# A change to a kernel

A Trainium2 kernel in Tile. Each change is traced through the code before it is run; then its result is given, and at the end why.

## The inputs

From the reference program:

~~~python
D_MODEL = 2048
BATCH = 1
SEQ = 256
DEPTH = 2
CHUNK = 64
N_MIXERS = 2
EPS = 1e-6
GLA_HEADS = 4
GLA_DK = D_MODEL // 2
GLA_DV = D_MODEL
GLA_DK_HEAD = GLA_DK // GLA_HEADS
GLA_DV_HEAD = GLA_DV // GLA_HEADS
GLA_GATE_RANK = 16
GLA_TAU = 16.0
GLA_IN = 2 * GLA_DK + 2 * GLA_DV + GLA_GATE_RANK
SGU_WIDTH = D_MODEL
SGU_BLOCK = 128
SGU_GROUPS = 8
SGU_GROUP_DIM = SGU_WIDTH // SGU_GROUPS
SGU_IN = 3 * SGU_WIDTH
N_GLA_LAYERS = (DEPTH + 1) // 2
N_SGU_LAYERS = DEPTH // 2
kernel_name = "hybrid_gla_sgu_sandwich_trunk"
_drawn_inputs = setup_inputs
def setup_inputs(seed: int = 0) -> dict:
    key = jax.random.key(seed)
    ks = jax.random.split(key, 15)
    f32 = jnp.float32
    nrm = lambda k, shape, scale: jax.random.normal(k, shape, f32) * scale
    return {
        "x": nrm(ks[0], (BATCH, SEQ, D_MODEL), 1.0),
        "norm_pre": 1.0 + nrm(ks[1], (DEPTH, D_MODEL), 0.02),
        "norm_post": 1.0 + nrm(ks[2], (DEPTH, D_MODEL), 0.02),
        "gla_w_in": nrm(ks[3], (N_GLA_LAYERS, D_MODEL, GLA_IN), D_MODEL ** -0.5),
        "gla_w_gate2": nrm(ks[4], (N_GLA_LAYERS, GLA_GATE_RANK, GLA_DK), GLA_GATE_RANK ** -0.5),
        "gla_b_gate": nrm(ks[5], (N_GLA_LAYERS, GLA_DK), 0.1),
        "gla_o_gain": 1.0 + nrm(ks[6], (N_GLA_LAYERS, GLA_DV), 0.02),
        "gla_w_out": nrm(ks[7], (N_GLA_LAYERS, GLA_DV, D_MODEL), GLA_DV ** -0.5),
        "sgu_w_in": nrm(ks[8], (N_SGU_LAYERS, D_MODEL, SGU_IN), D_MODEL ** -0.5),
        "sgu_ln_gain": 1.0 + nrm(ks[9], (N_SGU_LAYERS, SGU_WIDTH), 0.02),
        "sgu_ln_bias": nrm(ks[10], (N_SGU_LAYERS, SGU_WIDTH), 0.02),
        "sgu_w_spatial": nrm(ks[11], (N_SGU_LAYERS, SGU_GROUPS, SGU_BLOCK, SGU_BLOCK), SGU_BLOCK ** -0.5),
        "sgu_b_spatial": 1.0 + nrm(ks[12], (N_SGU_LAYERS, SGU_GROUPS, SGU_BLOCK), 0.1),
        "sgu_w_out": nrm(ks[13], (N_SGU_LAYERS, SGU_WIDTH, D_MODEL), SGU_WIDTH ** -0.5),
    }
def setup_inputs(seed=0):
    import zlib
    import numpy as np
    out = dict(_drawn_inputs(seed))
    spreads = {}
    factors = {}
    for name, (base, spread) in spreads.items():
        noise = np.random.default_rng([zlib.crc32(name.encode()), seed]).standard_normal(out[name].shape)
        drawn = base * np.exp(spread * noise) if base else spread * noise
        out[name] = __import__('jax').numpy.asarray(drawn.astype(out[name].dtype))
    for name, factor in factors.items():
        out[name] = (out[name] * factor).astype(out[name].dtype)
    return out
~~~

## The kernel

This version passes the check below. Lines that stand in the diff are not repeated here, as marked.

~~~python
from contextlib import ExitStack
import concourse.bass as bass
import concourse.tile as tile
from concourse import mybir
from concourse.masks import make_identity
from concourse._compat import with_exitstack
F32 = mybir.dt.float32
F32R = mybir.dt.float32r
BF16 = mybir.dt.bfloat16
AF = mybir.ActivationFunctionType
ALU = mybir.AluOpType
PSUM = bass.MemoryType.PSUM
P = 128
EPS = 1e-6
CHUNK = 64
HEADS = 4
# ... lines 17 to 22 stand in the diff
    tc: tile.TileContext,
    x: bass.AP,
    norm_pre: bass.AP,
    norm_post: bass.AP,
    gla_w_in: bass.AP,
    gla_w_gate2: bass.AP,
    gla_b_gate: bass.AP,
    gla_o_gain: bass.AP,
    gla_w_out: bass.AP,
    sgu_w_in: bass.AP,
    sgu_ln_gain: bass.AP,
    sgu_ln_bias: bass.AP,
    sgu_w_spatial: bass.AP,
    sgu_b_spatial: bass.AP,
    sgu_w_out: bass.AP,
    out: bass.AP,
):
    nc = tc.nc
    D = x.shape[2]
    KT = D // P
    NT = x.shape[1] // P
    DK = D // 2
    NJ = DK // P
    JH = NJ // HEADS
    DV = D // HEADS
# ... lines 48 to 74 stand in the diff
    ident = const.tile([P, P], F32, name="ident")
    make_identity(nc, ident)
    mhalf = const.tile([P, 1], F32, name="mhalf")
    nc.gpsimd.memset(mhalf, -0.5)
# ... lines 79 to 429 stand in the diff
]
_OUTS = [((1, 256, 2048), "float32")]
def kernel(**inputs):
    import numpy as _np
    import concourse.bacc as _bacc
    import concourse.tile as _tile
    from concourse import mybir as _mybir
    from concourse.bass_utils import run_bass_kernel_spmd as _run
    nc = _bacc.Bacc("TRN2", target_bir_lowering=False, num_devices=1)
    arrays, args = {}, []
    for name in _INS:
        a = _np.ascontiguousarray(inputs[name])
        arrays[f"in_{name}_dram"] = a
        args.append(nc.dram_tensor(f"in_{name}_dram", a.shape, _mybir.dt.from_np(a.dtype), kind="ExternalInput").ap())
    for i, (shape, dtype) in enumerate(_OUTS):
        dt = _mybir.dt.from_np(_np.dtype(dtype))
        args.append(nc.dram_tensor(f"out_{i}_dram", shape, dt, kind="ExternalOutput").ap())
    with _tile.TileContext(nc) as tc:
        trunk(tc, *args)
    r = _run(nc, [arrays], core_ids=[0])
    got = tuple(r.results[0][f"out_{i}_dram"] for i in range(len(_OUTS)))
    return got[0]
~~~

## The check

Each version is built for the chip and then run in the instruction-level simulator with its race detector on. The run must end, and the outputs must be finite and agree with the reference within bounds. A version can fail by a data race, a semaphore race, a deadlock, NaN or inf, wrong values, a read of memory that it has not written, or a refusal by the build. The simulator fills memory that was never written with NaN and refuses most reads of bytes that still belong to an earlier tile. Tile gives a tile its slot at its first write; tiles of one tag take their slots in the order in which the code first writes them, while other ready work may be reordered; a deadlock over slots is found when the kernel is built.

## Change 1, to the kernel above

~~~diff
--- before.py
+++ after.py
@@ -17,6 +17,12 @@
 RANK = 16
 TAU = 16.0
 GROUPS = 8
+KC = 2
+LAG = 4
+AHEAD = 2
+SLOTS = 23
+RAWS = 4
+SPLITS = 6
 @with_exitstack
 def trunk(
     ctx: ExitStack,
@@ -48,27 +54,118 @@
     GD = D // GROUPS
     xf = x[0]
     of = out[0]
+    C = CHUNK
+    S4 = [P, 4, NT * P]
     const = ctx.enter_context(tc.tile_pool(name="const", bufs=1))
-    big = ctx.enter_context(tc.tile_pool(name="big", bufs=6))
-    mid = ctx.enter_context(tc.tile_pool(name="mid", bufs=1))
-    wraw = ctx.enter_context(tc.tile_pool(name="wraw", bufs=3))
-    wsp = ctx.enter_context(tc.tile_pool(name="wsp", bufs=2))
-    work = ctx.enter_context(tc.tile_pool(name="work", bufs=2))
+    slots = ctx.enter_context(tc.tile_pool(name="slots", bufs=SLOTS))
+    wraw = ctx.enter_context(tc.tile_pool(name="wraw", bufs=RAWS))
+    wsp = ctx.enter_context(tc.tile_pool(name="wsp", bufs=SPLITS))
+    gains = ctx.enter_context(tc.tile_pool(name="gains", bufs=3))
+    work = ctx.enter_context(tc.tile_pool(name="work", bufs=3))
     stat = ctx.enter_context(tc.tile_pool(name="stat", bufs=1))
     acc = ctx.enter_context(tc.tile_pool(name="acc", bufs=4, space=PSUM))
     tps = ctx.enter_context(tc.tile_pool(name="tps", bufs=2, space=PSUM))
     aux = ctx.enter_context(tc.tile_pool(name="aux", bufs=2, space=PSUM))
     def small(name, n=1):
         return stat.tile([P, n], F32, name=name, tag=name)
+    def slot(shape, dtype, name):
+        return slots.tile(shape, dtype, name=name, tag="slot")
+    def w512(name, dtype=F32):
+        return work.tile([P, 512], dtype, name=name, tag="w512")
+    def load_split(parts, c):
+        w = sum(n for _, _, n in parts)
+        raw = wraw.tile([P, KC, w], F32, name="raw", tag="raw")
+        at = 0
+        for src, c0, n in parts:
+            nc.sync.dma_start(
+                raw[:, :, at : at + n],
+                src[c * KC * P : (c + 1) * KC * P, c0 : c0 + n].rearrange("(a p) n -> p a n", p=P),
+            )
+            at += n
+        hi = wsp.tile([P, KC, w], F32R, name="whi", tag="whi")
+        lo = wsp.tile([P, KC, w], F32R, name="wlo", tag="wlo")
+        nc.scalar.copy(hi, raw)
+        nc.vector.tensor_tensor(lo, raw, hi.bitcast(F32), op=ALU.subtract)
+        return hi, lo
+    NS = KT // KC
+    def run(groups):
+        split = {}
+        ps = {}
+        steps = [(g, c) for g in range(len(groups)) for c in range(NS)]
+        def fetch(i):
+            if i < len(steps) and i not in split:
+                g, c = steps[i]
+                split[i] = load_split(groups[g]["parts"], c)
+        def part(i, t):
+            g, c = steps[i]
+            grp = groups[g]
+            w = sum(n for _, _, n in grp["parts"])
+            if c == 0:
+                ps[g, t] = acc.tile([P, 512], F32, name="acc", tag="acc")
+            pt = ps[g, t][:, :w]
+            ah, al = grp["lhs"]()
+            sl = slice(t * P, (t + 1) * P)
+            wh, wl = split[i]
+            for k in range(KC):
+                kt = c * KC + k
+                xh, xl = ah[kt // 4][:, kt % 4, sl], al[kt // 4][:, kt % 4, sl]
+                nc.tensor.matmul(pt, xh, wh[:, k, :], start=kt == 0, stop=False)
+                nc.tensor.matmul(pt, xh, wl[:, k, :], start=False, stop=False)
+                nc.tensor.matmul(pt, xl, wh[:, k, :], start=False, stop=kt == KT - 1)
+            if c == NS - 1:
+                grp["done"](t, pt)
+        for i in range(len(steps) + LAG):
+            for d in range(AHEAD + 1):
+                fetch(i + d)
+            if i < len(steps):
+                part(i, 0)
+            if i >= LAG:
+                part(i - LAG, 1)
+    def split_T(dst, t, c, tp):
+        ah, al = dst
+        sl = slice(t * P, (t + 1) * P)
+        nc.scalar.copy(ah[c][:, :, sl], tp)
+        nc.vector.tensor_tensor(al[c][:, :, sl], tp, ah[c][:, :, sl].bitcast(F32), op=ALU.subtract)
+    def transpose4(src):
+        tp = tps.tile([P, 4, P], F32, name="tp", tag="tp")
+        for k in range(4):
+            nc.tensor.transpose(tp[:, k, :], src[:, k * P : (k + 1) * P], ident)
+        return tp
+    def new_T(name):
+        return (
+            [slot(S4, F32R, f"{name}h{c}") for c in range(4)],
+            [slot(S4, F32R, f"{name}l{c}") for c in range(4)],
+        )
+    def rstd(sumsq, n, name):
+        ms = small(name + "_ms")
+        nc.vector.tensor_scalar(ms, sumsq, 1.0 / n, EPS, op0=ALU.mult, op1=ALU.add)
+        r = small(name)
+        nc.gpsimd.tensor_tensor(r, ms, mhalf, op=ALU.pow)
+        return r
+    def sumsq(src, dst):
+        sq = work.tile([P, 512], BF16, name="sq", tag="sq", bufs=2)
+        nc.scalar.activation(sq[:, : src.shape[1]], src, AF.Square, accum_out=dst)
+    def row_rstd(src, name):
+        ss = small(name + "_ss", 4)
+        for c in range(4):
+            sumsq(src[:, c * 512 : (c + 1) * 512], ss[:, c : c + 1])
+        s1 = small(name + "_s1")
+        nc.vector.reduce_sum(s1, ss, axis=mybir.AxisListType.X)
+        return rstd(s1, D, name)
+    def bcast(vecs, c):
+        g = gains.tile([P, 2, 512], F32, name="gb", tag="gb")
+        for i, v in enumerate(vecs):
+            nc.gpsimd.dma_start(
+                g[:, i, :], v[c * 512 : (c + 1) * 512].unsqueeze(0).to_broadcast([P, 512])
+            )
+        return g
     xs = [const.tile([P, D], F32, name=f"x{t}", tag=f"x{t}") for t in range(NT)]
-    vec = const.tile([56, P], F32, name="vec")
+    vec = const.tile([24, P], F32, name="vec")
     nc.scalar.dma_start(vec[0:16], norm_pre[0].rearrange("(a p) -> a p", p=P))
-    nc.scalar.dma_start(vec[16:32], norm_pre[1].rearrange("(a p) -> a p", p=P))
-    nc.scalar.dma_start(vec[32:48], gla_o_gain[0].rearrange("(a p) -> a p", p=P))
-    nc.scalar.dma_start(vec[48:56], sgu_b_spatial[0])
-    for t in range(NT):
-        for c in range(4):
-            nc.sync.dma_start(
+    nc.scalar.dma_start(vec[16:24], sgu_b_spatial[0])
+    for c in range(4):
+        for t in range(NT):
+            nc.scalar.dma_start(
                 xs[t][:, c * 512 : (c + 1) * 512],
                 xf[t * P : (t + 1) * P, c * 512 : (c + 1) * 512],
             )
@@ -79,351 +176,359 @@
     U = const.tile([P, P + 2], F32, name="U")
     nc.gpsimd.memset(U, 0.0)
     for c in range(2):
-        r = slice(c * CHUNK, (c + 1) * CHUNK)
-        nc.gpsimd.memset(U[r, c * CHUNK : (c + 1) * CHUNK], 1.0 / TAU)
+        r = slice(c * C, (c + 1) * C)
+        nc.gpsimd.memset(U[r, r], 1.0 / TAU)
         nc.gpsimd.affine_select(
-            out=U[r, c * CHUNK : (c + 1) * CHUNK],
-            in_=U[r, c * CHUNK : (c + 1) * CHUNK],
-            pattern=[[-1, CHUNK]],
-            compare_op=ALU.is_gt,
-            fill=0.0,
-            base=0,
-            channel_multiplier=1,
+            out=U[r, r], in_=U[r, r], pattern=[[-1, C]], compare_op=ALU.is_gt,
+            fill=0.0, base=0, channel_multiplier=1,
         )
         nc.gpsimd.memset(U[r, P + c : P + c + 1], 1.0 / TAU)
-    wg2 = mid.tile([RANK + 1, DK], F32, name="wg2", tag="m4")
-    nc.scalar.dma_start(wg2[0:RANK], gla_w_gate2[0])
-    nc.scalar.dma_start(wg2[RANK : RANK + 1], gla_b_gate)
     vps = tps.tile([P, 512], F32, name="vps", tag="tp")
-    nc.tensor.transpose(vps[:, 0:56], vec, ident[0:56, 0:56])
-    vecT = const.tile([P, 56], F32, name="vecT")
-    nc.vector.tensor_copy(vecT, vps[:, 0:56])
-    gpre = [vecT[:, 0:16], vecT[:, 16:32]]
-    gout = vecT[:, 32:48]
-    bsp = vecT[:, 48:56]
-    def load_split(parts, kt0, nkt):
-        w = sum(n for _, _, n in parts)
-        raw = wraw.tile([P, nkt, w], F32, name="raw", tag="raw")
-        at = 0
-        for src, c0, n in parts:
-            nc.sync.dma_start(
-                raw[:, :, at : at + n],
-                src[kt0 * P : (kt0 + nkt) * P, c0 : c0 + n].rearrange(
-                    "(a p) n -> p a n", p=P
-                ),
-            )
-            at += n
-        hi = wsp.tile([P, nkt, w], F32R, name="whi", tag="whi")
-        lo = wsp.tile([P, nkt, w], F32R, name="wlo", tag="wlo")
-        nc.scalar.copy(hi, raw)
-        nc.vector.tensor_tensor(lo, raw, hi.bitcast(F32), op=ALU.subtract)
-        return hi, lo
-    def mm3(ps, ah, al, k, t, wh, wl, first, last):
-        sl = slice(t * P, (t + 1) * P)
-        nc.tensor.matmul(ps, ah[:, k, sl], wh, start=first, stop=False)
-        nc.tensor.matmul(ps, ah[:, k, sl], wl, start=False, stop=False)
-        nc.tensor.matmul(ps, al[:, k, sl], wh, start=False, stop=last)
-    KC = 4
-    def project(ah, al, parts):
-        w = sum(n for _, _, n in parts)
-        ps = [acc.tile([P, 512], F32, name="acc", tag="acc") for _ in range(NT)]
-        for c in range(KT // KC):
-            hi, lo = load_split(parts, c * KC, KC)
-            for k in range(KC):
-                kt = c * KC + k
-                for t in range(NT):
-                    mm3(ps[t][:, :w], ah, al, kt, t, hi[:, k, :], lo[:, k, :], kt == 0, kt == KT - 1)
-        return [p[:, :w] for p in ps]
-    def to_T(src, t, c, gain, ah, al):
-        ps = tps.tile([P, 4, P], F32, name="tp", tag="tp")
-        for k in range(4):
-            nc.tensor.transpose(ps[:, k, :], src[:, k * P : (k + 1) * P], ident)
-        sl = slice(t * P, (t + 1) * P)
-        ks = slice(c * 4, (c + 1) * 4)
-        if gain is not None:
-            tmp = work.tile([P, 4, P], F32, name="ttmp", tag="og", bufs=3)
+    nc.tensor.transpose(vps[:, 0:24], vec, ident[0:24, 0:24])
+    vecT = const.tile([P, 24], F32, name="vecT")
+    nc.vector.tensor_copy(vecT, vps[:, 0:24])
+    gpre0 = vecT[:, 0:16]
+    bsp = vecT[:, 16:24]
+    hT = new_T("hT")
+    for c in range(4):
+        for t in range(NT):
+            tp = transpose4(xs[t][:, c * 512 : (c + 1) * 512])
+            tmp = work.tile([P, 4, P], F32, name="ttmp", tag="w512")
             nc.vector.tensor_tensor(
-                tmp, ps, gain[:, ks].unsqueeze(2).to_broadcast([P, 4, P]), op=ALU.mult
-            )
-        else:
-            tmp = ps
-        nc.scalar.copy(ah[:, ks, sl], tmp)
-        nc.vector.tensor_tensor(al[:, ks, sl], tmp, ah[:, ks, sl].bitcast(F32), op=ALU.subtract)
-    def rstd(sumsq, n, name):
-        ms = small(name + "_ms")
-        nc.vector.tensor_scalar(ms, sumsq, 1.0 / n, EPS, op0=ALU.mult, op1=ALU.add)
-        r = small(name)
-        nc.gpsimd.tensor_tensor(r, ms, mhalf, op=ALU.pow)
-        return r
-    def row_rstd(src, name):
-        ss = small(name + "_ss")
-        sq = work.tile([P, D], BF16, name="sq", tag="sq", bufs=1)
-        nc.scalar.activation(sq, src, AF.Square, accum_out=ss)
-        return rstd(ss, D, name)
-    def new_T(name):
-        return (
-            big.tile([P, KT, NT * P], F32R, name=name + "h", tag="big"),
-            big.tile([P, KT, NT * P], F32R, name=name + "l", tag="big"),
-        )
-    hT = new_T("hT")
-    for t in range(NT):
-        for c in range(4):
-            to_T(xs[t][:, c * 512 : (c + 1) * 512], t, c, gpre[0], *hT)
+                tmp, tp, gpre0[:, c * 4 : c * 4 + 4].unsqueeze(2).to_broadcast([P, 4, P]), op=ALU.mult
+            )
+            split_T(hT, t, c, tmp)
     r0 = [row_rstd(xs[t], f"r0{t}") for t in range(NT)]
     W = gla_w_in[0]
     q0, k0, v0, g0, l0 = 0, DK, 2 * DK, 2 * DK + D, 2 * DK + 2 * D
-    qk = big.tile([P, 2, NT, DK], F32, name="qk", tag="big")
-    glr = [small(f"glr{t}", RANK) for t in range(NT)]
-    cols = [(0, 344), (344, 344), (688, 336)]
-    for i, (c0, n) in enumerate(cols):
-        parts = [(W, k0 + c0, n)] + ([(W, l0, RANK)] if i == 2 else [])
-        ps = project(*hT, parts)
-        for t in range(NT):
-            nc.vector.tensor_scalar(qk[:, 1, t, c0 : c0 + n], ps[t][:, :n], r0[t], None, op0=ALU.mult)
-            if i == 2:
-                nc.vector.tensor_scalar(glr[t], ps[t][:, n:], r0[t], None, op0=ALU.mult)
-    glrT = const.tile([RANK + 1, NT * P], F32, name="glrT")
-    nc.gpsimd.memset(glrT, 1.0)
-    gp = tps.tile([P, 512], F32, name="gp", tag="tp")
+    groups = []
+    def tok(name):
+        return [slot([P, NT, 512], F32, f"{name}{i}") for i in range(2)]
+    q, k, la, ek, kd, k2, qT = ([None] * 2 for _ in range(7))
+    st = {}
+    def q_done(i):
+        def f(t, ps):
+            if t == 0:
+                q[i] = slot([P, NT, 512], F32, f"q{i}")
+            nc.vector.tensor_scalar(
+                q[i][:, t, :], ps, r0[t], float((DK // HEADS) ** -0.5), op0=ALU.mult, op1=ALU.mult
+            )
+        return f
+    for i in range(2):
+        groups.append(dict(parts=[(W, q0 + i * 512, 512)], lhs=lambda: hT, done=q_done(i)))
+    wgr = slot([P, DK], F32, "wgr")
+    nc.gpsimd.memset(wgr, 0.0)
+    for b in range(4):
+        nc.gpsimd.dma_start(wgr[b * 32 : b * 32 + RANK], gla_w_gate2[0])
+        nc.gpsimd.dma_start(wgr[b * 32 + RANK : b * 32 + RANK + 1], gla_b_gate)
+    wg = slot([P, DK], F32R, "wg")
+    nc.scalar.copy(wg, wgr)
+    for b in (1, 3):
+        bs = slice(b * 32, b * 32 + 32)
+        nc.vector.tensor_tensor(wg[bs], wgr[bs], wg[bs].bitcast(F32), op=ALU.subtract)
+    G = [const.tile([P, 4, 32], F32, name=f"G{t}", tag=f"G{t}") for t in range(NT)]
+    GT = const.tile([P, NT * P], F32R, name="GT")
     for t in range(NT):
-        nc.tensor.transpose(gp[0:RANK, t * P : (t + 1) * P], glr[t], ident)
-    nc.vector.tensor_copy(glrT[0:RANK], gp[0:RANK, : NT * P])
-    gates = big.tile([P, 2, NT, DK], F32, name="gates", tag="big")
-    la = gates[:, 0]
-    ek = gates[:, 1].rearrange("p t (j s) -> p (t j s)", s=P).rearrange("p (j s) -> p j s", s=NT * P)
-    for t in range(NT):
-        for c in range(DK // 512):
+        nc.gpsimd.memset(G[t], 0.0)
+        nc.gpsimd.memset(G[t][:, 0:2, RANK : RANK + 1], 1.0)
+    eS = small("eS", NJ * 4).rearrange("p (j c) -> p j c", c=4)
+    dE = small("dE", NJ * 4).rearrange("p (j c) -> p j c", c=4)
+    dX = small("dX", NJ * 2).rearrange("p (j c) -> p j c", c=2)
+    def gates(t, ps):
+        ghi = small(f"ghi{t}", RANK)
+        gf = small(f"gf{t}", RANK)
+        nc.vector.tensor_scalar(gf, ps, r0[t], None, op0=ALU.mult)
+        ghr = stat.tile([P, RANK], F32R, name=f"ghr{t}", tag=f"ghr{t}")
+        nc.vector.tensor_copy(ghr, gf)
+        nc.vector.tensor_copy(G[t][:, 0, 0:RANK], ghr.bitcast(F32))
+        nc.vector.tensor_copy(G[t][:, 1, 0:RANK], ghr.bitcast(F32))
+        for b in (2, 3):
+            nc.vector.tensor_tensor(G[t][:, b, 0:RANK], gf, ghr.bitcast(F32), op=ALU.subtract)
+        gp = aux.tile([P, 512], F32, name="gp", tag="aux")
+        nc.tensor.transpose(gp[:, 0:P], G[t].rearrange("p b n -> p (b n)"), ident)
+        nc.vector.tensor_copy(GT[:, t * P : (t + 1) * P], gp[:, 0:P])
+        for c in range(2):
+            if t == 0:
+                la[c] = slot([P, NT, 512], F32, f"la{c}")
+                ek[c] = slot(S4, F32, f"ek{c}")
             zp = aux.tile([P, 512], F32, name="zp", tag="aux")
             nc.tensor.matmul(
-                zp, glrT[:, t * P : (t + 1) * P], wg2[:, c * 512 : (c + 1) * 512], start=True, stop=True
-            )
-            za = work.tile([P, 512], F32, name="za", tag="w512", bufs=3)
+                zp, GT[:, t * P : (t + 1) * P], wg[:, c * 512 : (c + 1) * 512], start=True, stop=True
+            )
+            za = w512("za")
             nc.scalar.activation(za, zp, AF.Abs)
             nc.scalar.activation(za, za, AF.Exp, scale=-1.0)
             nc.scalar.activation(za, za, AF.Ln, bias=1.0)
-            nc.vector.scalar_tensor_tensor(
-                la[:, t, c * 512 : (c + 1) * 512], zp, 0.0, za, op0=ALU.min, op1=ALU.subtract
-            )
-    ep = aux.tile([P, NJ, 2 * NT], F32, name="ep", tag="aux")
-    for t in range(NT):
-        for jj in range(NJ // 4):
-            sp = tps.tile([P, 4, P], F32, name="sp", tag="tp")
-            for j4 in range(4):
-                j = jj * 4 + j4
-                lhs = la[:, t, j * P : (j + 1) * P]
-                nc.tensor.matmul(sp[:, j4, :], lhs, U[:, 0:P], start=True, stop=True)
-                nc.tensor.matmul(ep[:, j, 2 * t : 2 * t + 2], lhs, U[:, P : P + 2], start=True, stop=True)
-            nc.scalar.activation(ek[:, jj * 4 : jj * 4 + 4, t * P : (t + 1) * P], sp, AF.Exp)
-    dE = small("dE", NJ * 4).rearrange("p (j c) -> p j c", c=4)
-    dS = small("dS", NJ)
-    dX = small("dX", NJ * 2).rearrange("p (j c) -> p j c", c=2)
-    nc.scalar.activation(dE, ep, AF.Exp)
-    eS = small("eS", NJ * 4).rearrange("p (j c) -> p j c", c=4)
-    nc.vector.tensor_copy(eS, ep)
-    nc.vector.tensor_tensor(dS, eS[:, :, 2], eS[:, :, 3], op=ALU.add)
-    nc.scalar.activation(dX[:, :, 1], dS, AF.Exp)
-    nc.vector.tensor_copy(dX[:, :, 0], dE[:, :, 2])
-    for i in range(2):
-        ps = project(*hT, [(W, q0 + i * 512, 512)])
-        for t in range(NT):
-            nc.vector.tensor_scalar(
-                qk[:, 0, t, i * 512 : (i + 1) * 512],
-                ps[t],
-                r0[t],
-                float((DK // HEADS) ** -0.5),
-                op0=ALU.mult,
-                op1=ALU.mult,
-            )
-    kk = big.tile([P, 2, NJ, NT * P], F32, name="kk", tag="big")
-    kd, k2 = kk[:, 0], kk[:, 1]
-    qq = big.tile([P, NJ, (NT + 1) * P], F32, name="qq", tag="big")
-    qT, qx = qq[:, :, : NT * P], qq[:, :, NT * P :]
-    A = mid.tile([P, HEADS, 3 * P], F32, name="A")
-    nc.gpsimd.memset(A, 0.0)
-    C = CHUNK
-    for t in range(NT):
-        for jj in range(NJ // 4):
-            js = slice(jj * 4, jj * 4 + 4)
-            kp = tps.tile([P, 4, P], F32, name="kp", tag="tp")
-            for j4 in range(4):
-                j = jj * 4 + j4
-                nc.tensor.transpose(kp[:, j4, :], qk[:, 1, t, j * P : (j + 1) * P], ident)
-            nc.vector.tensor_tensor(kd[:, js, t * P : (t + 1) * P], kp, ek[:, js, t * P : (t + 1) * P], op=ALU.mult)
-    for t in range(NT):
-        a = slice(t * P, t * P + C)
-        b = slice(t * P + C, (t + 1) * P)
-        nc.gpsimd.tensor_copy(k2[:, :, b], kd[:, :, b])
-        nc.vector.tensor_tensor(
-            k2[:, :, a], kd[:, :, a], dE[:, :, 2 * t + 1 : 2 * t + 2].to_broadcast([P, NJ, C]), op=ALU.mult
-        )
-    for t in range(NT):
-        for jj in range(NJ // 4):
-            js = slice(jj * 4, jj * 4 + 4)
-            qp = tps.tile([P, 4, P], F32, name="qp", tag="tp")
-            for j4 in range(4):
-                j = jj * 4 + j4
-                nc.tensor.transpose(qp[:, j4, :], qk[:, 0, t, j * P : (j + 1) * P], ident)
-            nc.scalar.copy(qT[:, js, t * P : (t + 1) * P], qp)
-    for c in range(2):
-        nc.vector.tensor_tensor(
-            qx[:, :, c * C : (c + 1) * C],
-            qT[:, :, P + c * C : P + (c + 1) * C],
-            dX[:, :, c : c + 1].to_broadcast([P, NJ, C]),
-            op=ALU.mult,
-        )
-    for h in range(HEADS):
-        sc = aux.tile([P, 512], F32, name="sc", tag="aux")
-        for t in range(NT):
-            o = t * P
+            nc.vector.scalar_tensor_tensor(la[c][:, t, :], zp, 0.0, za, op0=ALU.min, op1=ALU.subtract)
+        for j0, n in ((0, 2), (2, 2), (4, 2), (6, 2)):
+            sp = aux.tile([P, 2, P + 2], F32, name="sp", tag="aux")
+            for i in range(n):
+                j = j0 + i
+                nc.tensor.matmul(
+                    sp[:, i, :], la[j // 4][:, t, (j % 4) * P : (j % 4 + 1) * P], U, start=True, stop=True
+                )
+            jl = j0 % 4
+            nc.scalar.activation(ek[j0 // 4][:, jl : jl + n, t * P : (t + 1) * P], sp[:, :n, 0:P], AF.Exp)
+            nc.vector.tensor_copy(eS[:, j0 : j0 + n, 2 * t : 2 * t + 2], sp[:, :n, P : P + 2])
+        nc.scalar.activation(dE[:, :, 2 * t : 2 * t + 2], eS[:, :, 2 * t : 2 * t + 2], AF.Exp)
+        if t == 1:
+            dS = small("dS", NJ)
+            nc.vector.tensor_tensor(dS, eS[:, :, 2], eS[:, :, 3], op=ALU.add)
+            nc.vector.tensor_copy(dX[:, :, 0], dE[:, :, 2])
+            nc.scalar.activation(dX[:, :, 1], dS, AF.Exp)
+    A = [None] * 2
+    def keys(t):
+        a, b = slice(t * P, t * P + C), slice(t * P + C, (t + 1) * P)
+        tt = slice(t * P, (t + 1) * P)
+        for c in range(2):
+            js = slice(c * 4, c * 4 + 4)
+            if t == 0:
+                kd[c] = slot(S4, F32, f"kd{c}")
+                k2[c] = slot(S4, F32, f"k2{c}")
+                qT[c] = slot(S4, F32, f"qT{c}")
+            kp = transpose4(k[c][:, t, :])
+            nc.vector.tensor_tensor(kd[c][:, :, tt], kp, ek[c][:, :, tt], op=ALU.mult)
+            nc.gpsimd.tensor_copy(k2[c][:, :, b], kd[c][:, :, b])
+            nc.vector.tensor_tensor(
+                k2[c][:, :, a], kd[c][:, :, a],
+                dE[:, js, 2 * t + 1 : 2 * t + 2].to_broadcast([P, 4, C]), op=ALU.mult,
+            )
+            qp = transpose4(q[c][:, t, :])
+            nc.scalar.copy(qT[c][:, :, tt], qp)
+            if t == 1:
+                if c == 0:
+                    st["qx"] = slot([P, NJ, P], F32, "qx")
+                for e in range(2):
+                    es = slice(e * C, (e + 1) * C)
+                    nc.vector.tensor_tensor(
+                        st["qx"][:, js, es], qT[c][:, :, P + e * C : P + (e + 1) * C],
+                        dX[:, js, e : e + 1].to_broadcast([P, 4, C]), op=ALU.mult,
+                    )
+    def scores():
+        for h in range(HEADS):
+            if h % 2 == 0:
+                A[h // 2] = [slot([P, 2, 3 * P], F32R, f"A{h}{x}") for x in range(2)]
+                for x in range(2):
+                    nc.gpsimd.memset(A[h // 2][x].bitcast(F32), 0.0)
+            sc = aux.tile([P, 512], F32, name="sc", tag="aux")
+            for t in range(NT):
+                o = t * P
+                for jl in range(JH):
+                    j = h * JH + jl
+                    c, i = j // 4, j % 4
+                    nc.tensor.matmul(
+                        sc[0:C, o : o + C], kd[c][:, i, o : o + C], qT[c][:, i, o : o + C],
+                        start=jl == 0, stop=jl == JH - 1,
+                    )
+                for jl in range(JH):
+                    j = h * JH + jl
+                    c, i = j // 4, j % 4
+                    nc.tensor.matmul(
+                        sc[:, o + C : o + P], k2[c][:, i, o : o + P], qT[c][:, i, o + C : o + P],
+                        start=jl == 0, stop=jl == JH - 1,
+                    )
             for jl in range(JH):
                 j = h * JH + jl
                 nc.tensor.matmul(
-                    sc[0:C, o : o + C], kd[:, j, o : o + C], qT[:, j, o : o + C],
+                    sc[:, 2 * P : 3 * P], k2[j // 4][:, j % 4, 0:P], st["qx"][:, j, :],
                     start=jl == 0, stop=jl == JH - 1,
                 )
-            for jl in range(JH):
-                j = h * JH + jl
-                nc.tensor.matmul(
-                    sc[:, o + C : o + P], k2[:, j, o : o + P], qT[:, j, o + C : o + P],
-                    start=jl == 0, stop=jl == JH - 1,
-                )
-        for jl in range(JH):
-            j = h * JH + jl
-            nc.tensor.matmul(
-                sc[:, 2 * P : 3 * P], k2[:, j, 0:P], qx[:, j, :], start=jl == 0, stop=jl == JH - 1
-            )
-        sv = sc[:, 0 : 2 * P].rearrange("p (t s) -> p t s", s=P)
-        Av = A[:, h, 0 : 2 * P].rearrange("p (t s) -> p t s", s=P)
-        nc.vector.tensor_copy(Av[0:C, :, 0:C], sv[0:C, :, 0:C])
-        nc.vector.tensor_copy(Av[:, :, C:P], sv[:, :, C:P])
-        nc.vector.tensor_copy(A[:, h, 2 * P : 3 * P], sc[:, 2 * P : 3 * P])
-    v = big.tile([P, NT, D], F32, name="v", tag="big")
-    on = big.tile([P, NT, D], F32, name="on", tag="big")
+            ah, al = (A[h // 2][x][:, h % 2, :] for x in range(2))
+            def views(a):
+                v = a[:, 0 : 2 * P].rearrange("p (t s) -> p t s", s=P)
+                return v[0:C, :, 0:C], v[:, :, C:P], a[:, 2 * P : 3 * P]
+            for d, l, s in zip(views(ah), views(al), views(sc)):
+                nc.scalar.copy(d, s)
+                nc.vector.tensor_tensor(l, s, d.bitcast(F32), op=ALU.subtract)
+    kcols = [(0, 336), (336, 344), (680, 344)]
+    def k_done(i):
+        c0, n = kcols[i]
+        def f(t, ps):
+            if t == 0 and i == 0:
+                k[0] = slot([P, NT, 512], F32, "k0")
+            if t == 0 and i == 1:
+                k[1] = slot([P, NT, 512], F32, "k1")
+            if i == 0:
+                gates(t, ps[:, n:])
+            for c in range(2):
+                a, b = max(c0, c * 512), min(c0 + n, (c + 1) * 512)
+                if a < b:
+                    nc.vector.tensor_scalar(
+                        k[c][:, t, a - c * 512 : b - c * 512], ps[:, a - c0 : b - c0], r0[t], None, op0=ALU.mult
+                    )
+            if i == 2:
+                keys(t)
+                if t == 1:
+                    scores()
+        return f
+    for i, (c0, n) in enumerate(kcols):
+        parts = [(W, k0 + c0, n)] + ([(W, l0, RANK)] if i == 0 else [])
+        groups.append(dict(parts=parts, lhs=lambda: hT, done=k_done(i)))
+    on = [None] * HEADS
+    vh, vl = [None] * HEADS, [None] * HEADS
+    def v_done(h):
+        def f(t, ps):
+            if t == 0:
+                vh[h] = slot([P, NT, 512], F32R, f"vh{h}")
+                vl[h] = slot([P, NT, 512], F32R, f"vl{h}")
+                on[h] = slot([P, NT, 512], F32, f"on{h}")
+            nc.scalar.activation(vh[h][:, t, :], ps, AF.Copy, scale=r0[t])
+            nc.vector.scalar_tensor_tensor(
+                vl[h][:, t, :], ps, r0[t], vh[h][:, t, :].bitcast(F32), op0=ALU.mult, op1=ALU.subtract
+            )
+            if t == 0:
+                st["og", h] = bcast([gla_o_gain[0]], h)
+            op = aux.tile([P, 512], F32, name="op", tag="aux")
+            pairs = [(0, 0)] if t == 0 else [(2, 0), (1, 1)]
+            ops = []
+            for a, s in pairs:
+                ah, al = (A[h // 2][x][:, h % 2, a * P : (a + 1) * P] for x in range(2))
+                ops += [(ah, vh[h][:, s, :]), (ah, vl[h][:, s, :]), (al, vh[h][:, s, :])]
+            for i, (a, b) in enumerate(ops):
+                nc.tensor.matmul(op, a, b, start=i == 0, stop=i == len(ops) - 1)
+            ss = small(f"oss{h}{t}")
+            sumsq(op, ss)
+            ro = rstd(ss, DV, f"ro{h}{t}")
+            nc.vector.scalar_tensor_tensor(
+                on[h][:, t, :], op, ro, st["og", h][:, 0, :], op0=ALU.mult, op1=ALU.mult
+            )
+        return f
     for h in range(HEADS):
-        hs = slice(h * DV, (h + 1) * DV)
-        ps = project(*hT, [(W, v0 + h * DV, DV)])
-        for t in range(NT):
-            nc.scalar.activation(v[:, t, hs], ps[t], AF.Copy, scale=r0[t])
-        for t in range(NT):
-            op = aux.tile([P, 512], F32, name="op", tag="aux")
-            if t == 0:
-                nc.tensor.matmul(op, A[:, h, 0:P], v[:, 0, hs], start=True, stop=True)
-            else:
-                nc.tensor.matmul(op, A[:, h, 2 * P : 3 * P], v[:, 0, hs], start=True, stop=False)
-                nc.tensor.matmul(op, A[:, h, P : 2 * P], v[:, 1, hs], start=False, stop=True)
-            ss = small(f"oss{h}{t}")
-            sq = work.tile([P, 512], BF16, name="osq", tag="sq", bufs=1)
-            nc.scalar.activation(sq, op, AF.Square, accum_out=ss)
-            ro = rstd(ss, DV, f"ro{h}{t}")
-            nc.vector.tensor_scalar(on[:, t, hs], op, ro, None, op0=ALU.mult)
-    ogT = new_T("ogT")
+        groups.append(dict(parts=[(W, v0 + h * DV, DV)], lhs=lambda: hT, done=v_done(h)))
+    def new_T4(key, c, name):
+        if key not in st:
+            st[key] = ([None] * 4, [None] * 4)
+        st[key][0][c] = slot(S4, F32R, f"{name}h{c}")
+        st[key][1][c] = slot(S4, F32R, f"{name}l{c}")
+    def g_done(h):
+        def f(t, ps):
+            if t == 0:
+                new_T4("ogT", h, "ogT")
+            sg = w512("sg")
+            nc.scalar.activation(sg, ps, AF.Silu, scale=r0[t])
+            nc.vector.tensor_tensor(sg, on[h][:, t, :], sg, op=ALU.mult)
+            split_T(st["ogT"], t, h, transpose4(sg))
+        return f
     for h in range(HEADS):
-        hs = slice(h * DV, (h + 1) * DV)
-        ps = project(*hT, [(W, g0 + h * DV, DV)])
-        for t in range(NT):
-            sg = work.tile([P, 512], F32, name="sg", tag="w512", bufs=3)
-            nc.scalar.activation(sg, ps[t], AF.Silu, scale=r0[t])
-            og = work.tile([P, 512], F32, name="og", tag="og", bufs=3)
-            nc.vector.tensor_tensor(og, on[:, t, hs], sg, op=ALU.mult)
-            to_T(og, t, h, gout, *ogT)
-    def bcast(src, c0, n):
-        g = work.tile([P, n], F32, name="gb", tag="gb", bufs=2)
-        nc.gpsimd.dma_start(g, src[c0 : c0 + n].unsqueeze(0).to_broadcast([P, n]))
-        return g
-    def out_proj(aT, w_out, gain, name):
-        yg = big.tile([P, NT, D], F32, name="yg", tag="big")
+        groups.append(dict(parts=[(W, g0 + h * DV, DV)], lhs=lambda: hT, done=g_done(h)))
+    def out_groups(key, w_out, gain, name, end):
+        yg = [None] * 4
         ss = [small(f"{name}ss{t}", 4) for t in range(NT)]
+        def done(c):
+            def f(t, ps):
+                if t == 0:
+                    yg[c] = slot([P, NT, 512], F32, f"{name}g{c}")
+                    st[name, c] = bcast([gain], c)
+                sumsq(ps, ss[t][:, c : c + 1])
+                nc.vector.tensor_tensor(yg[c][:, t, :], ps, st[name, c][:, 0, :], op=ALU.mult)
+                if c == 3:
+                    s1 = small(f"{name}s{t}")
+                    nc.vector.reduce_sum(s1, ss[t], axis=mybir.AxisListType.X)
+                    end(t, yg, rstd(s1, D, f"{name}r{t}"))
+            return f
+        return [
+            dict(parts=[(w_out, c * 512, 512)], lhs=lambda: st[key], done=done(c)) for c in range(4)
+        ]
+    def add_y(t, c, yg, r):
+        cs = slice(c * 512, (c + 1) * 512)
+        nc.vector.scalar_tensor_tensor(
+            xs[t][:, cs], yg[c][:, t, :], r, xs[t][:, cs], op0=ALU.mult, op1=ALU.add
+        )
+    r1 = [None] * NT
+    def end0(t, yg, r):
         for c in range(4):
-            cs = slice(c * 512, (c + 1) * 512)
-            gb = bcast(gain, c * 512, 512)
-            ps = project(*aT, [(w_out, c * 512, 512)])
-            for t in range(NT):
-                sq = work.tile([P, 512], BF16, name="ysq", tag="sq", bufs=1)
-                nc.scalar.activation(sq, ps[t], AF.Square, accum_out=ss[t][:, c : c + 1])
-                nc.vector.tensor_tensor(yg[:, t, cs], ps[t], gb, op=ALU.mult)
-        rs = []
-        for t in range(NT):
-            s1 = small(f"{name}s{t}")
-            nc.vector.reduce_sum(s1, ss[t], axis=mybir.AxisListType.X)
-            rs.append(rstd(s1, D, f"{name}r{t}"))
-        return yg, rs
-    yg, ry = out_proj(ogT, gla_w_out[0], norm_post[0], "y0")
-    h2 = new_T("h2")
-    for t in range(NT):
-        for c in range(4):
-            cs = slice(c * 512, (c + 1) * 512)
-            nc.vector.scalar_tensor_tensor(
-                xs[t][:, cs], yg[:, t, cs], ry[t], xs[t][:, cs], op0=ALU.mult, op1=ALU.add
-            )
-            to_T(xs[t][:, cs], t, c, gpre[1], *h2)
-    r1 = [row_rstd(xs[t], f"r1{t}") for t in range(NT)]
-    wsr = mid.tile([P, GROUPS, P], F32, name="wsr", tag="m4")
-    nc.gpsimd.dma_start(wsr, sgu_w_spatial[0].rearrange("g i j -> i g j"))
-    wsT = mid.tile([P, GROUPS, P], F32, name="wsT")
-    for c in range(GROUPS // 4):
-        wp = tps.tile([P, 4, P], F32, name="wp", tag="tp")
-        for g in range(4):
-            nc.tensor.transpose(wp[:, g, :], wsr[:, c * 4 + g, :], ident)
-        nc.vector.tensor_copy(wsT[:, c * 4 : c * 4 + 4, :], wp)
-    nc.gpsimd.memset(wsT[C:P, :, 0:C], 0.0)
+            if t == 0:
+                new_T4("h2", c, "h2")
+                st["gp1", c] = bcast([norm_pre[1]], c)
+            add_y(t, c, yg, r)
+            hp = w512("hp")
+            nc.gpsimd.tensor_tensor(hp, xs[t][:, c * 512 : (c + 1) * 512], st["gp1", c][:, 0, :], op=ALU.mult)
+            split_T(st["h2"], t, c, transpose4(hp))
+        r1[t] = row_rstd(xs[t], f"r1{t}")
+    groups += out_groups("ogT", gla_w_out[0], norm_post[0], "y0", end0)
     W2 = sgu_w_in[0]
-    vg = big.tile([P, NT, D], F32, name="vg", tag="big")
+    vg = [None] * 4
+    nh, nl = [None] * 4, [None] * 4
     bst = [small(f"bst{t}", 4 * 6).rearrange("p (c s) -> p c s", s=6) for t in range(NT)]
+    wsT = [None] * 2
+    def spatial_weights():
+        wsr = slot([P, GROUPS, P], F32, "wsr")
+        nc.gpsimd.dma_start(wsr, sgu_w_spatial[0].rearrange("g i j -> i g j"))
+        for x in range(2):
+            wsT[x] = slot([P, GROUPS, P], F32R, f"wsT{x}")
+        for c in range(GROUPS // 4):
+            gs = slice(c * 4, c * 4 + 4)
+            wp = transpose4(wsr[:, gs, :].rearrange("p g j -> p (g j)"))
+            nc.scalar.copy(wsT[0][:, gs, :], wp)
+            nc.vector.tensor_tensor(wsT[1][:, gs, :], wp, wsT[0][:, gs, :].bitcast(F32), op=ALU.subtract)
+        for x in range(2):
+            nc.gpsimd.memset(wsT[x][C:P, :, 0:C].bitcast(F32), 0.0)
+    def vg_done(c):
+        def f(t, ps):
+            if t == 0:
+                vg[c] = slot([P, NT, 512], F32, f"vg{c}")
+            if t == 0 and c == 1:
+                spatial_weights()
+            nc.scalar.activation(vg[c][:, t, :], ps, AF.Gelu_apprx_tanh, scale=r1[t])
+            nc.vector.bn_stats(bst[t][:, c, :], vg[c][:, t, :])
+            if c == 3:
+                mv = small(f"mv{t}", 2)
+                nc.vector.bn_aggr(mv, bst[t].rearrange("p c s -> p (c s)"))
+                rv = rstd(mv[:, 1:2], 1.0, f"rv{t}")
+                for e in range(4):
+                    if t == 0:
+                        st["ln", e] = bcast([sgu_ln_gain[0], sgu_ln_bias[0]], e)
+                        nh[e] = slot([P, NT, 512], F32R, f"nh{e}")
+                        nl[e] = slot([P, NT, 512], F32R, f"nl{e}")
+                    a = vg[e][:, t, :]
+                    nc.vector.tensor_scalar(a, a, mv[:, 0:1], rv, op0=ALU.subtract, op1=ALU.mult)
+                    nc.gpsimd.tensor_tensor(a, a, st["ln", e][:, 0, :], op=ALU.mult)
+                    nc.gpsimd.tensor_tensor(a, a, st["ln", e][:, 1, :], op=ALU.add)
+                    nc.scalar.copy(nh[e][:, t, :], a)
+                    nc.vector.tensor_tensor(nl[e][:, t, :], a, nh[e][:, t, :].bitcast(F32), op=ALU.subtract)
+        return f
     for c in range(4):
-        cs = slice(c * 512, (c + 1) * 512)
-        ps = project(*h2, [(W2, D + c * 512, 512)])
-        for t in range(NT):
-            nc.scalar.activation(vg[:, t, cs], ps[t], AF.Gelu_apprx_tanh, scale=r1[t])
-            nc.vector.bn_stats(bst[t][:, c, :], vg[:, t, cs])
-    mv = [small(f"mv{t}", 2) for t in range(NT)]
-    for t in range(NT):
-        nc.vector.bn_aggr(mv[t], bst[t].rearrange("p c s -> p (c s)"))
-        rv = rstd(mv[t][:, 1:2], 1.0, f"rv{t}")
-        nc.vector.tensor_scalar(vg[:, t], vg[:, t], mv[t][:, 0:1], rv, op0=ALU.subtract, op1=ALU.mult)
+        groups.append(dict(parts=[(W2, D + c * 512, 512)], lhs=lambda: st["h2"], done=vg_done(c)))
+    u = [None] * 4
+    def u_done(c):
+        def f(t, ps):
+            if t == 0:
+                u[c] = slot([P, NT, 512], F32, f"u{c}")
+            nc.scalar.activation(u[c][:, t, :], ps, AF.Gelu_apprx_tanh, scale=r1[t])
+        return f
     for c in range(4):
-        cs = slice(c * 512, (c + 1) * 512)
-        gb = bcast(sgu_ln_gain[0], c * 512, 512)
-        bb = bcast(sgu_ln_bias[0], c * 512, 512)
-        for t in range(NT):
-            nc.vector.tensor_tensor(vg[:, t, cs], vg[:, t, cs], gb, op=ALU.mult)
-            nc.vector.tensor_tensor(vg[:, t, cs], vg[:, t, cs], bb, op=ALU.add)
-    u = big.tile([P, NT, D], F32, name="u", tag="big")
-    for c in range(4):
-        cs = slice(c * 512, (c + 1) * 512)
-        ps = project(*h2, [(W2, c * 512, 512)])
-        for t in range(NT):
-            nc.scalar.activation(u[:, t, cs], ps[t], AF.Gelu_apprx_tanh, scale=r1[t])
-    tT = new_T("tT")
-    for c in range(4):
-        cs = slice(c * 512, (c + 1) * 512)
-        ps = project(*h2, [(W2, 2 * D + c * 512, 512)])
-        for t in range(NT):
-            sg = work.tile([P, 512], F32, name="sg2", tag="w512", bufs=3)
-            nc.scalar.activation(sg, ps[t], AF.Silu, scale=r1[t])
-            nc.vector.tensor_tensor(u[:, t, cs], u[:, t, cs], sg, op=ALU.mult)
+        groups.append(dict(parts=[(W2, c * 512, 512)], lhs=lambda: st["h2"], done=u_done(c)))
+    def sg_done(c):
+        def f(t, ps):
+            if t == 0:
+                new_T4("tT", c, "tT")
+            sg = w512("sg2")
+            nc.scalar.activation(sg, ps, AF.Silu, scale=r1[t])
+            uc = u[c][:, t, :]
+            nc.vector.tensor_tensor(uc, uc, sg, op=ALU.mult)
             vp = aux.tile([P, 512], F32, name="vp", tag="aux")
+            tt = w512("tt")
             for e in range(2):
                 g = 2 * c + e
-                nc.tensor.matmul(
-                    vp[:, e * GD : (e + 1) * GD], wsT[:, g, :], vg[:, t, g * GD : (g + 1) * GD],
-                    start=True, stop=True,
+                es = slice(e * GD, (e + 1) * GD)
+                wh, wl = wsT[0][:, g, :], wsT[1][:, g, :]
+                nc.tensor.matmul(vp[:, es], wh, nh[c][:, t, es], start=True, stop=False)
+                nc.tensor.matmul(vp[:, es], wh, nl[c][:, t, es], start=False, stop=False)
+                nc.tensor.matmul(vp[:, es], wl, nh[c][:, t, es], start=False, stop=True)
+                nc.vector.scalar_tensor_tensor(
+                    tt[:, es], vp[:, es], bsp[:, g : g + 1], uc[:, es], op0=ALU.add, op1=ALU.mult
                 )
-            tt = work.tile([P, 512], F32, name="tt", tag="og", bufs=3)
-            for e in range(2):
-                g = 2 * c + e
-                nc.vector.scalar_tensor_tensor(
-                    tt[:, e * GD : (e + 1) * GD], vp[:, e * GD : (e + 1) * GD], bsp[:, g : g + 1],
-                    u[:, t, g * GD : (g + 1) * GD], op0=ALU.add, op1=ALU.mult,
-                )
-            to_T(tt, t, c, None, *tT)
-    yg, ry = out_proj(tT, sgu_w_out[0], norm_post[1], "y1")
-    for t in range(NT):
+            split_T(st["tT"], t, c, transpose4(tt))
+        return f
+    for c in range(4):
+        groups.append(dict(parts=[(W2, 2 * D + c * 512, 512)], lhs=lambda: st["h2"], done=sg_done(c)))
+    def end1(t, yg, r):
         for c in range(4):
+            add_y(t, c, yg, r)
             cs = slice(c * 512, (c + 1) * 512)
-            nc.vector.scalar_tensor_tensor(
-                xs[t][:, cs], yg[:, t, cs], ry[t], xs[t][:, cs], op0=ALU.mult, op1=ALU.add
-            )
             nc.sync.dma_start(of[t * P : (t + 1) * P, cs], xs[t][:, cs])
+    groups += out_groups("tT", sgu_w_out[0], norm_post[1], "y1", end1)
+    run(groups)
 _INS = [
     "x", "norm_pre", "norm_post", "gla_w_in", "gla_w_gate2", "gla_b_gate", "gla_o_gain", "gla_w_out",
     "sgu_w_in", "sgu_ln_gain", "sgu_ln_bias", "sgu_w_spatial", "sgu_b_spatial", "sgu_w_out",
~~~

### Trace

1. Hunks in order, no judgement.
 - Constants: `KC = 2`, `LAG = 4`, `AHEAD = 2`, `SLOTS = 23`, `RAWS = 4`, `SPLITS = 6`.
 - Pools: `big` and `mid` become tag `slot` (23). `wraw` has 4 buffers, `wsp` 6 per tag, `gains` tag `gb` 3, `work` tag `w512` 3 and `sq` 2. PSUM `acc` 4, `tps` 2, `aux` 2.
 - `run(groups)`: a software pipeline of 33 groups of 8 steps; `part(i, 1)` trails `part(i, 0)` by 4 steps.
 - `vec` shrinks to 24 rows; the gains `norm_pre[1]` and `gla_o_gain` move to `bcast`; the x loads move to the scalar queue.
 - GLA: `gates`, `keys`, `scores`, `v_done`, `g_done` become callbacks; A, v and the gate become hi/lo F32R.
 - SGU and output: `out_groups`, `end0`, `vg_done`, `u_done`, `sg_done`, `end1`.

2. Space. A slot is at most 4 KiB per partition: S4 is 4·256·4, `wgr` is 1024·4, `qx` is 8·128·4. Slots take 92 KiB, raw 16, whi and wlo 48, gb 12, w512 6, sq 2, xs 16, other constants about 4: 196 KiB plus a few KiB of small tiles. The Trainium skill's SBUF page gives about 208 KiB usable. PSUM is 4 + 2 + 2 = 8 banks, and `sp` is 2·130·4 = 1040 bytes, inside one bank. This fits.

3. The `wsp` ring. At iteration i, `fetch(i + 2)` wants the buffer of split i−4, whose last reader `part(i - LAG, 1)` is written later in the same iteration. Can this cycle? `part(i-4, 1)` needs split i−4, already loaded, and its accumulator. It needs nothing from split i+2, so it may be scheduled first. At i=4, split 6 waits for split 0, which `part(0, 1)` then frees. It stalls but progresses.

4. `acc`. Group g opens t=0 at step 8g, closes it at 8g+7, opens t=1 at 8g+4 and closes it at 8g+11. At most two accumulators are open, out of four buffers. Each holds one group in its own bank, with `start=kt == 0` on its first matmul only. Closed.

5. Slots, GLA half. hT takes 8, wg 1 (wgr transient), q 2: 11. Group 2 adds la0, la1, ek0, ek1 and k0: 16. After `gates(1)`, wg and la are free: 13; k1 makes 14. `keys(0)` adds six: 20; `qx` makes 21. q, k and ek then go: 15, and `scores` adds four A tiles: 19. Each v group adds 3 and returns vh and vl; each g group adds 2 and returns one `on`. No point passes 23.

6. Slots, later half. At group 16: ogT 8, yg 4, h2 8 make 20. At group 20: h2 8, wsT 2, vg 4, nh and nl 8 make 22. At group 25: h2 8, wsT 2, nh/nl 8, u 4 make 22, and tTh0 and tTl0 want two more: 24. Does tTl0 deadlock? Its write waits until one of u0, nh0, nl0 is free. Their last readers belong to t=1 of group 25, which uses the second `tps` buffer at most and already allocated inputs. The vp matmuls free nh0 and nl0 without touching tT. It stalls, then progresses.

7. Gate algebra. Rows 0..16 of each 32-row block of `wg` hold weights and bias, hi in blocks 0 and 2, lo in 1 and 3. G holds hi, hi, lo, lo with the one-column only in blocks 0 and 1, so the bias enters as hi + lo once. `memset(wgr, 0.0)` and `memset(G[t], 0.0)` cover the padding. The A tiles are zeroed before the partial copies. Closed.

8. `gb` through the v and y groups. `st["og", h]` lives from t=0 to t=1 of one group, one tile at a time. `st[name, c]` likewise. Three buffers suffice there.

9. `gb` in `end0`. Group 16's `done(3)(0)` runs `end0(0, …)`, which loops c = 0..3:
 `st["gp1", c] = bcast([norm_pre[1]], c)`
 `hp = w512("hp")`
 `nc.gpsimd.tensor_tensor(hp, xs[t][...], st["gp1", c][:, 0, :], op=ALU.mult)`
 The same four `gp1` tiles are read again in `end0(1, …)`, since the `bcast` sits under `if t == 0`. So each `gp1` tile lives from t=0 to t=1: four tiles in three buffers. `st["y0", 3]` holds one buffer as well until the t=1 multiply.

10. Which buffer serves gp1_3? gp1_0 and gp1_1 take two. gp1_2 waits for `st["y0", 3]`, released by `nc.vector.tensor_tensor(yg[c][:, t, :], ps, st[name, c][:, 0, :], …)` at t=1; that multiply needs none of the `gp1` tiles, so it can move ahead. gp1_3 then needs one of gp1_0, gp1_1, gp1_2, all still to be read by `end0(1)`. The earliest release is gp1_0's, after hp(t=1, c=0).

11. Can hp(t=1, c=0) run ahead of the blocked t=0, c=3 work? Its inputs are ready: `add_y(1, 0, yg, r)` needs yg0 and the t=1 statistic, neither tied to gp1_3. But `hp` is a fresh tile of tag `w512`, and tiles of one tag are first written in code order. The code writes hp(t=0, c=3) before hp(t=1, c=0), and hp(t=0, c=3) reads gp1_3.

12. The cycle: gp1_3's DMA waits for gp1_0's buffer; gp1_0 waits for hp(1, 0) to read it; hp(1, 0) waits behind hp(0, 3) in the `w512` order; hp(0, 3) waits for gp1_3. Every later `w512` and `gb` first write is stuck too. No timing enters: four tiles against three buffers is fixed.

13. A contrast in `vg_done(3)`: `st["ln", e]` is also four tiles in three buffers across t. There the t=1 readers write `a = vg[e][:, t, :]`, already allocated, and nh0 at t=1 is not a first write. ln_0 can be released by reordering, so that place alone would progress. This shows the `hp` tile is what closes the cycle in `end0`.

14. Operands. GpSimd's `hp` reads xs and gb in SBUF, not PSUM. The F32R memsets go through `.bitcast(F32)`. The DVE reads at most one PSUM input in `split_T` and in `vl`. Partition starts are multiples of 32 in `wg[bs]`. No refusal follows from these lines.

15. Forecast. The `gb`/`w512` cycle in `end0` holds on every schedule and would be found while the kernel is built, before simulation. The tight slot count at group 25 is only a stall. A deadlock is expected, with the remaining doubt in how strictly the order within a tag is kept.

Verdict before the run: it deadlocks (chance of passing: 8 in 100).

### Result

The version deadlocked.

~~~text
DeadlockException: Deadlock detected!
Tile whi_3477 (needed by I-3479, InstTensorCopy from kernel.py::87) is waiting for a slot of tag 'whi' (without tag= or offset=, a tile's tag is its name) of pool 'wsp' (bufs=6); all of that tag's slots are held by whi_3221, whi_3239, whi_3340, whi_3359, whi_3377, whi_3395.
Tile gb_3305 (needed by I-3306, InstDMACopy from kernel.py::158) is waiting for a slot of tag 'gb' (without tag= or offset=, a tile's tag is its name) of pool 'gains' (bufs=3); all of that tag's slots are held by gb_3263, gb_3277, gb_3291.
Tile raw_3551 (needed by I-3552, InstDMACopy from kernel.py::80) is waiting for a slot of tag 'raw' (without tag= or offset=, a tile's tag is its name) of pool 'wraw' (bufs=4); all of that tag's slots are held by raw_3475, raw_3494, raw_3512, raw_3530.
If the tiles on a line above must be live at the same time, raise bufs= for their tag or give some of them another tag.
  line 552, in kernel: with _tile.TileContext(nc) as tc:
~~~

## Trying a fix

Steps 9 to 12 found this fault. `gb_3305` is the tile of `st["gp1", 3]`; `gb_3263`, `gb_3277` and `gb_3291` are its three predecessors, filling `bufs=3`. The `whi` and `raw` waits follow. The pool has to supply a fourth buffer.

~~~diff
--- before.py
+++ after.py
@@ -61,5 +61,5 @@
     wraw = ctx.enter_context(tc.tile_pool(name="wraw", bufs=RAWS))
     wsp = ctx.enter_context(tc.tile_pool(name="wsp", bufs=SPLITS))
-    gains = ctx.enter_context(tc.tile_pool(name="gains", bufs=3))
+    gains = ctx.enter_context(tc.tile_pool(name="gains", bufs=4))
     work = ctx.enter_context(tc.tile_pool(name="work", bufs=3))
     stat = ctx.enter_context(tc.tile_pool(name="stat", bufs=1))
~~~

Four buffers hold all `gp1` tiles. The last waits only for `st["y0", 3]`, whose t=1 multiply needs none of them, so hp(t=0, c=3) can run. The four `ln` tiles fit too. The cost is 4 KiB per partition, about 200 KiB plus small tiles, under about 208. The remaining risk lies later: `tTl0` needs a 24th slot until `nh0`, `nl0` or `u0` is freed, and races and values have not been checked yet. Chance of passing: 79 in 100.

The patched version passed the check.

The run confirms that a fourth `gb` buffer removes the deadlock and that no race or wrong value lay behind it; the patched version was not run on a chip. The patch cures the fault for the check, adds no order and keeps every part of the change, for 4 KiB per partition. The same line also gives the four `ln` tiles of `vg_done` a buffer each; whether they pass with three was not tested.

## Why change 1 failed

The rule that closes the cycle is that tiles of one tag are first written in code order; it is a Tile rule stated with the check. Before the change these lines took the gain from `gpre[1]`, columns of the constant tile `vecT`, so `h2` needed no `gb` buffer; the one `bcast` tile per chunk in `out_proj` served both t before the next chunk.

On a chip. The build stops while the instructions are being ordered, so no program exists and nothing reaches a chip.

The trace in hindsight. Steps 9 to 12 decided it and hold. The y0 buffer of step 10 had been released, as that step said it could be.

Step 6 is false in "uses the second `tps` buffer at most and already allocated inputs": t=1 of that group also first-writes `sg2`, `vp` and `tt`. Its count of 24 against 23 is right. The patched version keeps those lines and 23 slots and passed, which bears out that the wait at `tTl0` is no deadlock.

Step 13, the `ln` tiles in three buffers, was not run: the patched version has four. Step 15's doubt about how strictly the order within a tag is kept was needless: the rule stated with the check gives that order, and the first result fits it.

To carry over. When a loop over four chunks stores tiles at t=0 for reuse at t=1, compare the number kept with the tag's `bufs`, and if more are kept, check whether the t=1 reader that would free one first needs a new tile, of any tag, whose first write comes in code order after a blocked first write of that same tag.
